# A change to a kernel

A Trainium2 kernel in Tile. Each change is traced through the code before it is run; then its result is given, and at the end why.

## The inputs

From the reference program:

~~~python
D_MODEL = 2048
BATCH = 1
SEQ = 512
DEPTH = 1
CONV_WIDTH = D_MODEL // 2
CONV_K = 3
HEAD_DIM = 128
ATTN_WIDTH = D_MODEL // 2
N_HEADS = ATTN_WIDTH // HEAD_DIM
D_FF = 4 * D_MODEL
BLOCK_Q = 128
EPS = 1e-6
SPLIT_SIZES = (CONV_WIDTH, CONV_WIDTH, CONV_WIDTH,
               ATTN_WIDTH, ATTN_WIDTH, ATTN_WIDTH,
               N_HEADS, D_MODEL, D_MODEL)
IN_COLS = sum(SPLIT_SIZES)
SPLIT_POINTS = tuple(int(v) for v in np.cumsum(SPLIT_SIZES)[:-1])
kernel_name = "hybrid_conv_fox_gated_block"
_drawn_inputs = setup_inputs
def setup_inputs(seed: int = 0) -> dict:
    key = jax.random.key(seed)
    ks = jax.random.split(key, 14)
    nrm = jax.random.normal
    x = nrm(ks[0], (BATCH, SEQ, D_MODEL), jnp.float32)
    g_mix = 1.0 + 0.02 * nrm(ks[1], (DEPTH, D_MODEL), jnp.float32)
    w_in = nrm(ks[2], (DEPTH, D_MODEL, IN_COLS), jnp.float32) * D_MODEL ** -0.5
    b_f = 2.0 + 0.5 * nrm(ks[3], (DEPTH, N_HEADS), jnp.float32)
    b_gate = 0.02 * nrm(ks[4], (DEPTH, 2 * D_MODEL), jnp.float32)
    conv_w = nrm(ks[5], (DEPTH, CONV_K, CONV_WIDTH), jnp.float32) * CONV_K ** -0.5
    w_conv_out = nrm(ks[6], (DEPTH, CONV_WIDTH, D_MODEL), jnp.float32) * CONV_WIDTH ** -0.5
    w_attn_out = nrm(ks[7], (DEPTH, ATTN_WIDTH, D_MODEL), jnp.float32) * ATTN_WIDTH ** -0.5
    w_mix_out = nrm(ks[8], (DEPTH, D_MODEL, D_MODEL), jnp.float32) * D_MODEL ** -0.5
    g_mlp = 1.0 + 0.02 * nrm(ks[9], (DEPTH, D_MODEL), jnp.float32)
    w_ff1 = nrm(ks[10], (DEPTH, D_MODEL, D_FF), jnp.float32) * D_MODEL ** -0.5
    w_ff2 = nrm(ks[11], (DEPTH, D_FF, D_MODEL), jnp.float32) * D_FF ** -0.5
    g_final = 1.0 + 0.02 * nrm(ks[12], (D_MODEL,), jnp.float32)
    return {"x": x, "g_mix": g_mix, "w_in": w_in, "b_f": b_f, "b_gate": b_gate,
            "conv_w": conv_w, "w_conv_out": w_conv_out, "w_attn_out": w_attn_out,
            "w_mix_out": w_mix_out, "g_mlp": g_mlp, "w_ff1": w_ff1, "w_ff2": w_ff2,
            "g_final": g_final}
def setup_inputs(seed=0):
    import zlib
    import numpy as np
    out = dict(_drawn_inputs(seed))
    spreads = {}
    factors = {'g_mix': 2.867, 'b_gate': 8.0, 'g_mlp': 11.716, 'g_final': 8.474}
    for name, (base, spread) in spreads.items():
        noise = np.random.default_rng([zlib.crc32(name.encode()), seed]).standard_normal(out[name].shape)
        drawn = base * np.exp(spread * noise) if base else spread * noise
        out[name] = __import__('jax').numpy.asarray(drawn.astype(out[name].dtype))
    for name, factor in factors.items():
        out[name] = (out[name] * factor).astype(out[name].dtype)
    return out
~~~

## The kernel

This version passes the check below. Parts that the changes do not touch are left out, as marked.

~~~python
from contextlib import ExitStack
import concourse.bass as bass
import concourse.tile as tile
from concourse import mybir
from concourse._compat import with_exitstack
from concourse.masks import make_identity
F32 = mybir.dt.float32
F32R = mybir.dt.float32r
BF16 = mybir.dt.bfloat16
AF = mybir.ActivationFunctionType
ALU = mybir.AluOpType
AX = mybir.AxisListType
P = 128
S = 512
D = 2048
KT = D // P
NT = S // P
HS = S // 2
CW = D // 2
CT = CW // P
AW = D // 2
NH = AW // P
DFF = 4 * D
EPS = 1e-6
NEG = -1.0e30
COL_K, COL_Q = 3 * CW + AW, 3 * CW
COL_AV = 3 * CW + 2 * AW
COL_F = COL_AV + AW
COL_GC = COL_F + NH
COL_GA = COL_GC + D
VW = AW // 4
V1W = (AW // 2 + NH) // 2
QSCALE = float(P) ** -0.5
WBUF, SHIFT, PAD = 33 * 64, 16, 16
ORDER = ("A11", "A12", "S4", "S2", "S3", "S1", "A22")
PLACE = {"A11": 0, "A12": 1, "S4": 2, "S2": 3, "S1": 4, "S3": 5, "A22": 6}
@with_exitstack
def tile_hybrid_block(ctx: ExitStack, tc, x, g_mix, w_in, b_f, b_gate, conv_w, w_conv_out,
# ... lines 39 to 43 left out
    const = ctx.enter_context(tc.tile_pool(name="const", bufs=1))
    stat = ctx.enter_context(tc.tile_pool(name="stat", bufs=2))
    main = ctx.enter_context(tc.tile_pool(name="main", bufs=1))
    pp = ExitStack()
    psum = pp.enter_context(tc.tile_pool(name="psum", bufs=1, space=bass.MemoryType.PSUM, reuse_waits="tile"))
    dram = ctx.enter_context(tc.tile_pool(name="dram", bufs=1, space=bass.MemoryType.DRAM))
    def phase(name):
        return tc.tile_pool(name=name, bufs=1, reuse_waits="tile")
    def bank(i, name):
        return psum.tile([P, S], F32, tag=f"p{i}", name=name)
    def pair(i, dt, name):
        return main.tile([P, 2, D], dt, tag=f"t{i}", name=name)
    def otile(shape, name, dt=F32):
        return main.tile(shape, dt, tag="o", name=name, bufs=5)
    v_d = dram.tile([NT, P, AW], F32, name="v_d")
    kq_d = dram.tile([2, NH, P, S], F32, name="kq_d")
    z_d = dram.tile([3, CT, P, S], F32, name="z_d")
    g_d = dram.tile([2, KT, P, S], F32, name="g_d")
    ys_d = dram.tile([P, 2, CT // 2, 7, HS], F32, name="ys_d")
    held_d = dram.tile([4, P, S], F32, name="held_d")
    a_d = dram.tile([CT, P, S], F32, name="a_d")
    x1_d = dram.tile([NT, P, D], F32, name="x1_d")
    s_d = [dram.tile([P, 2, 4, 7, HS], F32, name=f"s_d{i}") for i in range(DFF // 1024)]
    warm = const.tile([P, 1], F32, name="warm")
    nc.vector.memset(warm, 0.0)
    nc.scalar.activation(out=warm, in_=warm, func=AF.Square)
    ident = const.tile([P, P], F32, name="ident")
    make_identity(nc, ident)
    mhalf = const.tile([P, 1], F32, name="mhalf")
    nc.gpsimd.memset(mhalf, -0.5)
    NV = 4 * KT + 3 * CT
    cols = const.tile([P, NV], F32, name="cols")
    bf = const.tile([P, NH], F32, name="bf")
    fl = const.tile([P, NT, NH], F32, name="fl")
    gmixT, gmlpT = cols[:, 0:KT], cols[:, KT:2 * KT]
    bgT = cols[:, 2 * KT:4 * KT]
    cwT = cols[:, 4 * KT:]
    def split(src, hi, lo, one=1.0):
        nc.scalar.activation(out=hi, in_=src, func=AF.Copy, scale=one)
        nc.vector.tensor_tensor(out=lo, in0=src, in1=hi.bitcast(F32), op=ALU.subtract)
    def sub(out, a, b):
        nc.vector.tensor_tensor(out=out, in0=a, in1=b, op=ALU.subtract)
    def add(out, a, b):
        nc.vector.tensor_tensor(out=out, in0=a, in1=b, op=ALU.add)
    def parts(shape, at=0):
        q, w = shape[1:]
        return tuple(main.tile([P, WBUF], F32R, tag=tag, name=tag, bufs=2)[:, at:at + q * w]
                     .rearrange("p (q c) -> p q c", q=q) for tag in ("th", "tl"))
    otile([P, 2, V1W], "lay")
    for i in range(4):
        main.tile([P, KT // 2, V1W], F32, tag=f"x{i}", name="lay")
    main.tile([P, PAD], F32, tag="pad", name="lay")
# ... lines 96 to 98 left out
    for i in range(8):
        bank(i, "lay")
    def mm_cols(ps, Sx, hi, lo, first, extra=None):
        ps = ps[0].rearrange("p (j s) -> p j s", j=2)
        nq = hi.shape[1]
        for part in range(2):
            for q in range(nq):
# ... lines 106 to 111 left out
                for j in range(2):
                    o, js = ps[:, j, :], slice(j * P, (j + 1) * P)
                    if part == 0:
                        nc.tensor.matmul(o, hi[:, q, js], Sh, start=first and q == 0 and j == 0, stop=False,
                                         skip_group_check=True)
                        nc.tensor.matmul(o, hi[:, q, js], Sl, start=False, stop=False, skip_group_check=True)
                    else:
                        nc.tensor.matmul(o, lo[:, q, js], Sh, start=False, stop=q == nq - 1, skip_group_check=True)
    def mm_rows(ps, Sx, hi, lo, first, blocks=range(2)):
        nq, w = hi.shape[1], hi.shape[2]
        for b in blocks:
            o = ps[b][:, :w] if len(ps) == 2 else ps[0][:, b * w:(b + 1) * w]
            begin = first and (b == 0 or len(ps) == 2)
            ts = slice(b * P, (b + 1) * P)
            for part in range(2):
                for q in range(nq):
                    Sh, Sl = (e[:, ts] for e in Sx(q))
                    if part == 0:
                        nc.tensor.matmul(o, Sh, hi[:, q, :], start=begin and q == 0, stop=False, skip_group_check=True)
                        nc.tensor.matmul(o, Sl, hi[:, q, :], start=False, stop=False, skip_group_check=True)
                    else:
                        nc.tensor.matmul(o, Sh, lo[:, q, :], start=False, stop=q == nq - 1, skip_group_check=True)
    def moving(t):
        return lambda q: (t[:, 0, q, :], t[:, 1, q, :])
    free, later = [0, 1, 2, 3], []
    class Group:
        def __init__(self, view, c1, c2, w, ST, mm, banks, put, scale=1.0, extra={}):
            self.extra = extra
            self.view, self.cs, self.w, self.ST, self.mm, self.banks = view, (c1, c2), w, ST, mm, banks
            self.put, self.scale, self.at = put, scale, {}
            self.nq = view.shape[0] // (2 * P)
        def load(self, i, j):
            t = main.tile([P, self.nq, self.w], F32, tag=f"x{free[0]}", name=f"x{i}{j}")
            self.at[i, j] = free.pop(0)
            c = self.cs[j]
            src = self.view[:, c:c + self.w].rearrange("(q two p) c -> two p q c", two=2, p=P)
            nc.sync.dma_start(out=t, in_=src[i])
            return t
        def acc(self, which):
            return [bank(i, which) for i in self.banks["abcd".index(which)]]
        def run(self, ps, n, src, first):
            hi, lo = parts([P, self.nq, self.w], SHIFT if self.w == HS else 0)
            split(src, hi, lo)
            if n in self.extra:
                self.mm(ps, self.ST(n), hi, lo, first, self.extra[n])
            else:
                self.mm(ps, self.ST(n), hi, lo, first)
        def snap(self, ps, scale=1.0):
            s = otile([P, 2, self.w], "o")
            if len(ps) == 1:
                nc.scalar.activation(out=s, in_=ps[0][:, :2 * self.w].rearrange("p (b c) -> p b c", b=2), func=AF.Copy,
                                     scale=scale)
            else:
                for b in range(2):
                    nc.scalar.activation(out=s[:, b, :], in_=ps[b][:, :self.w], func=AF.Copy, scale=scale)
            return s
        def plus(self, s, ps, scale=1.0):
            if len(ps) == 1:
                pairs = [(s, ps[0][:, :2 * self.w].rearrange("p (b c) -> p b c", b=2))]
            else:
                pairs = [(s[:, b, :], ps[b][:, :self.w]) for b in range(2)]
            for o, p in pairs:
                if scale == 1.0:
                    add(o, p, o)
                else:
                    nc.vector.scalar_tensor_tensor(out=o, in0=p, scalar=scale, in1=o, op0=ALU.mult, op1=ALU.add)
        def done(self, *ij):
            free.append(self.at.pop(ij))
        def head(self, keep=False, between=lambda: None, order=((0, 0), (1, 0)), rows=lambda i: None):
            X = self.X = {}
# ... lines 182 to 190 left out
            self.plus(s1, b)
            if not keep:
                self.done(0, 0)
                self.done(1, 0)
            self.put(0, 0, s1)
        def quarters(self, *order):
            X = self.X if self.at else {}
            for ij in order:
                if ij not in self.at:
                    X[ij] = self.load(*ij)
            return X
        def tail(self):
            X = self.quarters((0, 1), (1, 1))
# ... lines 204 to 230 left out
        def tail2(self):
            X = self.quarters((0, 1), (0, 0), (1, 1), (1, 0))
# ... lines 233 to 260 left out
    def eights(t, w=S):
        return tuple(t[:, e].rearrange("p (k s) -> p k s", s=w) for e in range(2))
    def wchunk(view, k0, c0, slot):
        raw = main.tile([P, 4, S], F32, tag=f"x{slot}", name="raw")
        nc.sync.dma_start(out=raw, in_=view[k0 * P:(k0 + 4) * P, c0:c0 + S].rearrange("(q p) c -> p q c", p=P))
        hi, lo = parts([P, 4, S])
        split(raw, hi, lo)
        return hi, lo
    turns, cycle = [0], [0, 3, 2]
    def slot():
        turns[0] += 1
        return cycle[turns[0] % 3]
    def gemm_t(view, kt, c0, act, banks, consume):
        ps = [bank(i, "pt") for i in banks]
        for k0 in range(0, kt, 4):
            hi, lo = wchunk(view, k0, c0, slot())
            for j in range(4):
                js = slice(j * P, (j + 1) * P)
                for q in range(4):
                    k = k0 + q
                    xh, xl = act(k)
                    nc.tensor.matmul(ps[j], hi[:, q, js], xh, start=k == 0, stop=False)
                    nc.tensor.matmul(ps[j], hi[:, q, js], xl, start=False, stop=False)
                    nc.tensor.matmul(ps[j], lo[:, q, js], xh, start=False, stop=k == kt - 1)
        for j in range(4):
            consume(j, ps[j])
    def mm3(ps, xh, xl, hi, lo, first, last):
        nc.tensor.matmul(ps, xh, hi, start=first, stop=False)
        nc.tensor.matmul(ps, xh, lo, start=False, stop=False)
        nc.tensor.matmul(ps, xl, hi, start=False, stop=last)
    def gemm_n(view, kt, c0, act, banks, consume, toks=range(NT), between={}):
        ps = {t: bank(i, "pn") for t, i in zip(toks, banks)}
        for k0 in range(0, kt, 4):
            hi, lo = wchunk(view, k0, c0, slot())
            for t in toks:
                for q in range(4):
                    xh, xl = act(k0 + q, t)
                    mm3(ps[t], xh, xl, hi[:, q, :], lo[:, q, :], k0 + q == 0, k0 + q == kt - 1)
            between.get(k0 // 4, lambda: None)()
        for t in toks:
            consume(t, ps[t])
    def rstd_of(part, both=False):
        v = stat.tile([P, 1], F32, tag="v", name="v")
        nc.vector.tensor_reduce(out=v, in_=part, axis=AX.X, op=ALU.add)
        r = stat.tile([P, 1], F32, tag="r", name="r")
        nc.gpsimd.tensor_tensor(out=r, in0=v, in1=mhalf, op=ALU.pow)
        return (v, r) if both else r
    def square_part(src, part, junk):
        nc.scalar.activation(out=junk, in_=src, func=AF.Square, scale=D ** -0.5, accum_out=part)
    class Quarters:
        def __init__(self, ph, gT):
            self.gT = gT
            self.ST = {}
            for n in ("A11", "A12"):
                self.tiles(n)
            self.h1 = self.quad(pair(PLACE["S1"], F32, "h1"))
            self.h2 = self.quad(ph.tile([P, 2, D], F32, tag="h", name="h2"))
            self.H = {(0, 0): self.h1[:, 1], (1, 0): self.h1[:, 0], (0, 1): self.h2[:, 1], (1, 1): self.h2[:, 0]}
        def moving(self, n):
            return moving(self.ST[n])
        def quad(self, t):
            return t.rearrange("p e (q s) -> p e q s", q=KT // 2)
        def tiles(self, n):
            self.ST[n] = self.quad(pair(PLACE[n], F32R, n))
        def put(self, n, src, ts=slice(0, HS), one=1.0):
            split(src[:, :, ts], self.ST[n][:, 0, :, ts], self.ST[n][:, 1, :, ts], one)
        def turn(self, ts, cs, dgs, banks):
            n = S // (P * len(ts))
            out = []
            for c, i in zip(range(cs.start, cs.stop, n), banks):
                pt = bank(i, "ptr").rearrange("p (k s) -> p k s", k=n)
                for k in range(n):
                    for e, t in enumerate(ts):
                        nc.tensor.matmul(pt[:, k, e * P:(e + 1) * P], xin[t][:, (c + k) * P:(c + k + 1) * P], dgs[t],
                                         start=True, stop=True)
                out.append((c, pt))
            return out
        def gained(self, t, turned):
            i, ts = t // 2, slice(t % 2 * P, (t % 2 + 1) * P)
            for c, pt in turned:
                p2 = pt.rearrange("p (q two) b -> p two q b", two=2)
                g2 = self.gT[:, c:c + 4].rearrange("p (q two) -> p two q", two=2)
                for par in range(2):
                    nc.vector.tensor_tensor(out=self.H[i, par][:, c // 2:c // 2 + 2, ts], in0=p2[:, par],
                                            in1=g2[:, par].unsqueeze(2).to_broadcast([P, 2, P]), op=ALU.mult)
        def gained_both(self, i, turned):
            for c, pt in turned:
                for k in range(2):
                    o, g = self.H[i, k][:, c // 2, :], self.gT[:, c + k:c + k + 1]
                    if c % 4:
                        nc.vector.tensor_scalar(out=o, in0=pt[:, k, :], scalar1=g, scalar2=None, op0=ALU.mult)
                    else:
                        nc.scalar.activation(out=o, in_=pt[:, k, :], func=AF.Copy, scale=g)
        def sums(self):
            H = self.H
            add(H[1, 1], H[1, 0], H[1, 1])
            sub(H[1, 0], H[0, 0], H[1, 0])
            sub(H[0, 0], H[1, 1], H[0, 0])
            sub(H[0, 1], H[0, 1], H[0, 0])
            for n, h in (("S4", (0, 1)), ("S2", (0, 0)), ("S3", (1, 0)), ("S1", (1, 1))):
                self.tiles(n)
                self.put(n, H[h])
# ... lines 363 to 366 left out
    def load_rows(t, n, queues):
        w = D // n
        for i in range(n):
            queues[i % len(queues)].dma_start(out=xin[t][:, i * w:(i + 1) * w], in_=x[t * P:(t + 1) * P, i * w:(i + 1) * w])
    load_rows(0, 4, (nc.sync,))
    load_rows(1, 2, (nc.sync,))
    rows = main.tile([NV, P], F32, tag="x3", name="rows")
# ... lines 374 to 382 left out
    ss1 = const.tile([P, NT, 5], F32, name="ss1")
# ... lines 384 to 387 left out
    dgs = {t: main.tile([P, WBUF], F32, tag="th", name="dg", bufs=2)[:, :P] for t in (1, 0)}
    dgs.update((t, dg2[:, t % 2 * P:(t % 2 + 1) * P]) for t in (2, 3))
    def squares(t, n):
        w = D // n
        for i in range(n):
            square_part(xin[t][:, i * w:(i + 1) * w], ss1[:, t, i:i + 1], junk[:, i * w:(i + 1) * w])
    def factors_of(ts):
        n = len(ts)
        v, r = (stat.tile([P, 2], F32, tag=f"{k}2", name=k) for k in "vr")
        t = slice(ts[0], ts[0] + n)
        nc.gpsimd.tensor_tensor(out=v[:, :n], in0=ss1[:, t, 0], in1=ss1[:, t, 4], op=ALU.add)
        nc.gpsimd.tensor_tensor(out=r[:, :n], in0=v[:, :n], in1=mhalf.to_broadcast([P, n]), op=ALU.pow)
        for k, t in enumerate(ts):
            nc.scalar.activation(out=dgs[t], in_=ident, func=AF.Copy, scale=r[:, k:k + 1])
    nc.vector.memset(ss1[:, 2:4, 0:1], 1.0)
    squares(0, 4)
    nc.vector.tensor_scalar(out=dgs[0], in0=ident, scalar1=rstd_of(ss1[:, 0, :]), scalar2=None, op0=ALU.mult)
    Q1.gained(0, Q1.turn((0,), range(0, KT), dgs, (0, 1, 2, 5)))
    Q1.put("A11", Q1.H[0, 0], slice(0, P))
# ... lines 407 to 412 left out
    def store_v(c0, w):
        def put(i, j, v):
            c = c0 + j * w
            n = min(w, AW - c)
            nc.gpsimd.dma_start(out=v_d[2 * i:2 * i + 2, :, c:c + n].rearrange("t p c -> p t c"), in_=v[:, :, :n])
            if n < w:
                add(fl[:, 2 * i:2 * i + 2, :], v[:, :, n:], bf.unsqueeze(1).to_broadcast([P, 2, NH]))
        return put
    def store_kq(hp):
        def put(i, j, v):
            nc.gpsimd.dma_start(out=kq_d[j, 2 * hp:2 * hp + 2, :, i * HS:(i + 1) * HS].rearrange("b p c -> p b c"), in_=v)
        return put
# ... lines 425 to 427 left out
    def kq(hp, banks):
        return Group(w_in, COL_K + hp * HS, COL_Q + hp * HS, HS, Q1.moving, mm_cols, banks, store_kq(hp), QSCALE,
                     extra={"S3": "first"})
    def steady(n):
        return ((2 + n % 2,), (3 - n % 2,), (0,), (1,))
    def whole(g):
        g.head(True)
        g.tail2()
# ... lines 436 to 453 left out
    def at(name, shape=None, dt=F32):
        return pb.tile(shape or [P, S], dt, tag="at", name=name, bufs=6)
    fa = const.tile([P, NT, NH], F32, name="fa")
# ... lines 457 to 459 left out
    lf = const.tile([P, NT, NH], F32, name="lf")
    nc.vector.tensor_scalar(out=lf, in0=fl, scalar1=0.0, scalar2=None, op0=ALU.min)
    nc.vector.tensor_tensor(out=lf, in0=lf, in1=fa, op=ALU.subtract)
    ut = at("ut")
# ... lines 464 to 466 left out
    pc = bank(4, "pc")
    for t in range(NT):
        nc.tensor.matmul(pc[:NH, t * P:], lf[:, t, :], ut[:, :S - t * P], start=(t == 0), stop=(t == NT - 1))
    ncT = at("ncT", [NH, S])
    nc.vector.tensor_scalar(out=ncT, in0=pc[:NH, :], scalar1=-1.0, scalar2=None, op0=ALU.mult)
    pcn = bank(5, "pcn")
    for t in range(NT):
        nc.tensor.transpose(pcn[:, t * NH:(t + 1) * NH], ncT[:, t * P:(t + 1) * P], ident[:NH, :NH])
    cn = const.tile([P, NT, NH], F32, name="cn")
    nc.vector.tensor_scalar(out=cn.rearrange("p t h -> p (t h)"), in0=pcn[:, :NT * NH], scalar1=-1.0, scalar2=None,
                            op0=ALU.mult)
    identb = const.tile([P, P], BF16, name="identb")
    nc.vector.tensor_copy(identb, ident)
    maskb = const.tile([P, P], BF16, name="maskb")
# ... lines 481 to 483 left out
    cparts = pb.tile([96, S], BF16, name="cparts")
    nc.gpsimd.memset(cparts, 0.0)
    c1 = at("c1", [NH, S])
    nc.vector.tensor_copy(cparts[0:NH, :], ncT)
    nc.vector.tensor_tensor(out=c1, in0=ncT, in1=cparts[0:NH, :], op=ALU.subtract)
    nc.vector.tensor_copy(cparts[32:32 + NH, :], c1)
    c1b = at("c1b", [NH, S], BF16)
    nc.vector.tensor_copy(c1b, c1)
    c2 = at("c2", [NH, S])
    nc.vector.tensor_tensor(out=c2, in0=c1, in1=c1b, op=ALU.subtract)
    nc.vector.tensor_copy(cparts[64:64 + NH, :], c2)
    sel = pb.tile([96, NH, P], BF16, name="sel")
    nc.gpsimd.memset(sel, 0.0)
    nc.vector.memset(warm, 1.0)
    for b in range(3):
        nc.scalar.activation(out=sel[32 * b:32 * b + NH, :, :], in_=identb[0:NH, 0:NH].unsqueeze(2).to_broadcast([NH, NH, P]),
                             func=AF.Copy, scale=warm[0:NH, :])
    mt = [0]
    def m1(name):
        mt[0] += 1
        return bank(4 + mt[0] % 4, name)
    def attend(h):
        kT, qT = at("kT"), at("qT")
        nc.sync.dma_start(out=kT, in_=kq_d[0, h])
        nc.sync.dma_start(out=qT, in_=kq_d[1, h])
        vv = at("vv", [P, NT, P])
        nc.sync.dma_start(out=vv, in_=v_d[:, :, h * P:(h + 1) * P].rearrange("t p c -> p t c"))
        o = bank(4, "o")
        for qi in range(NT):
            n = (qi + 1) * P
            qs = slice(qi * P, n)
            sc = bank(5 + 2 * (qi % 2), "sc")
            nc.tensor.matmul(sc[:, :n], qT[:, qs], kT[:, :n], start=True, stop=False)
            nc.tensor.matmul(sc[:, :n], sel[:, h, :], cparts[:, :n], start=False, stop=False)
            nc.tensor.matmul(sc[:, qs], identb, maskb, start=False, stop=True)
            nm = stat.tile([P, 1], F32, tag="nm", name="nm")
            nc.vector.tensor_reduce(out=nm, in_=sc[:, :n], axis=AX.X, op=ALU.max, negate=True)
            bias = stat.tile([P, 1], F32, tag="bias", name="bias")
            nc.vector.scalar_tensor_tensor(out=bias, in0=nm, scalar=cn[:, qi, h:h + 1], in1=cn[:, qi, h:h + 1],
                                           op0=ALU.subtract, op1=ALU.add)
            p = at("p")
            sm = stat.tile([P, 1], F32, tag="sm", name="sm")
            nc.scalar.activation(out=p[:, :n], in_=sc[:, :n], func=AF.Exp, bias=bias, accum_out=sm)
            rs = stat.tile([P, 1], F32, tag="rs", name="rs")
            nc.vector.reciprocal(out=rs, in_=sm)
            nc.vector.tensor_scalar(out=p[:, :n], in0=p[:, :n], scalar1=rs, scalar2=None, op0=ALU.mult)
            tp = bank(6, "tp")
            for ki in range(qi + 1):
                nc.tensor.transpose(tp[:, ki * P:(ki + 1) * P], p[:, ki * P:(ki + 1) * P], ident)
            pt = at("pt")
            nc.vector.tensor_copy(pt[:, :n], tp[:, :n])
            for ki in range(qi + 1):
                nc.tensor.matmul(o[:, qs], vv[:, ki, :], pt[:, ki * P:(ki + 1) * P], start=(ki == 0), stop=(ki == qi))
        ov = at("ov")
        nc.scalar.activation(out=ov, in_=o, func=AF.Copy)
        nc.gpsimd.dma_start(out=a_d[h], in_=ov)
    begin = [const.tile([P, 1], F32, name=f"begin{q}") for q in range(CT // 2)]
    for b in begin:
        nc.vector.memset(b, 1.0)
    def conv_load(q):
        tiles = []
        for e in range(2):
            t = {n: pq.tile([P, S], F32, tag=f"{n}{e}", name=n) for n in ("cb", "cc", "cv")}
            for k, n in enumerate(("cb", "cc", "cv")):
                nc.gpsimd.dma_start(out=t[n], in_=z_d[k, 2 * q + e])
            t["u"] = pq.tile([P, S + 2], F32, tag=f"u{e}", name="u")
            tiles.append(t)
        return tiles
    def conv_sums(q, tiles):
        nc.vector.memset(begin[q], 1.0)
        for e, t in enumerate(tiles):
            f, u, y = 2 * q + e, t["u"], t["cv"]
            nc.gpsimd.memset(u[:, 0:2], 0.0)
            nc.vector.scalar_tensor_tensor(out=u[:, 2:], in0=t["cv"], scalar=begin[q], in1=t["cc"], op0=ALU.mult,
                                           op1=ALU.mult)
            w = [cwT[:, i * CT + f:i * CT + f + 1] for i in range(3)]
            nc.vector.tensor_scalar(out=y, in0=u[:, 0:S], scalar1=w[0], scalar2=None, op0=ALU.mult)
            for i in (1, 2):
                nc.vector.scalar_tensor_tensor(out=y, in0=u[:, i:S + i], scalar=w[i], in1=y, op0=ALU.mult, op1=ALU.add)
            nc.vector.tensor_tensor(out=y, in0=t["cb"], in1=y, op=ALU.mult)
        even, odd, s13, s24 = tiles[0]["cv"], tiles[1]["cv"], tiles[0]["cc"], tiles[0]["cb"]
        a11, a21, a12, a22 = even[:, :HS], even[:, HS:], odd[:, :HS], odd[:, HS:]
        add(s13[:, :HS], a21, a22)
        sub(s13[:, HS:], a11, a21)
        sub(s24[:, :HS], s13[:, :HS], a11)
        sub(s24[:, HS:], a12, s24[:, :HS])
        for t, h, n, w in ((even, tiles[0]["u"], 0, HS), (odd, tiles[1]["u"], 1, S), (s13, tiles[1]["cc"], 3, S),
                           (s24, tiles[1]["cb"], 5, S)):
            split(t[:, :w], h[:, :w].bitcast(F32R), t[:, :w])
            for e, o in enumerate((h, t)):
                nc.gpsimd.dma_start(out=ys_d[:, e, q, n:n + w // HS], in_=o[:, :w].rearrange("p (n s) -> p n s", s=HS))
    def apart(i, name="S4", row=4):
        spare = bank(i, "spare")
        def extra(q, Sh, h):
            if q == row:
                nc.tensor.matmul(spare[:, :192], h[:, :P], Sh[:, :192], start=True, stop=True)
        return {name: extra}
    n = 0
    for g in (4, 2, 0, 5, 3, 1):
        def put_z(i, j, v, g=g):
            f = 4 * (g % 2) + 2 * j
            nc.gpsimd.dma_start(out=z_d[g // 2, f:f + 2, :, i * HS:(i + 1) * HS].rearrange("b p c -> p b c"), in_=v)
        if n < NH // 2:
            for h in (2 * n, 2 * n + 1):
                attend(h)
        whole(Group(w_in, g * S, g * S + HS, HS, Q1.moving, mm_cols, steady(n), put_z,
                    extra={} if n < NH // 2 else {"A11": "first", **apart(4, "S2", 0)}))
        n += 1
    ph.close()
    ph = ExitStack()
    pq = ph.enter_context(phase("pq"))
    for f in range(0, KT, 2):
        q = f // 4 if f % 4 == 0 else None
        if q is not None:
            tiles = conv_load(q)
        def put_g(i, j, v, f=f, q=q):
            one = 1.0 if q is None or (i, j) != (1, 1) else begin[q]
            for b in range(2):
                k = j * KT + f + b
                nc.scalar.activation(out=v[:, b, :], in_=v[:, b, :], func=AF.Sigmoid, bias=bgT[:, k:k + 1], scale=one)
            nc.gpsimd.dma_start(out=g_d[j, f:f + 2, :, i * HS:(i + 1) * HS].rearrange("b p c -> p b c"), in_=v)
        whole(Group(w_in, COL_GC + f * P, COL_GA + f * P, HS, Q1.moving, mm_cols, steady(n), put_g,
                    extra=apart(4, "S2", 0)))
        if q is not None:
            conv_sums(q, tiles)
        n += 1
    YS = {}
    def load_y(t, names, at):
        for e in range(2):
            nc.gpsimd.dma_start(out=t[:, e].bitcast(F32), in_=ys_d[:, e, :, at:at + len(names)])
        for e, n in enumerate(names):
            YS[n] = moving(t[:, :, :, e])
    for place, names, first in ((0, ("A11", "A12"), 0), (1, ("S1", "S3"), 3), (5, ("S2", "S4"), 5)):
        load_y(main.tile([P, 2, CT // 2, 2, HS], F32R, tag=f"t{place}", name="ys"), names, first)
    ph.close()
    ph = ExitStack()
    pc_ = ph.enter_context(phase("pc"))
    load_y(pc_.tile([P, 2, CT // 2, 1, HS], F32R, tag="y22", name="ys"), ("A22",), 2)
    cycle[:], turns[0] = [i for i in free if i != 1], 2
    def attention():
        r = []
        for i, place in enumerate((cycle[2], 1)):
            raw = main.tile([P, 4, S], F32, tag=f"x{place}", name="araw")
            nc.sync.dma_start(out=raw, in_=a_d[4 * i:4 * i + 4].rearrange("k p s -> p k s"))
            hi, lo = eights(pair((3, 2)[i], F32R, "act"))
            split(raw, hi, lo)
            r.append((hi, lo))
        return lambda k: tuple(e[:, k % 4, :] for e in r[k // 4])
    class Columns(Group):
        def load(self, i, j):
            if (1 - i, j) not in self.at:
                self.at[i, j] = main.tile([P, 2, self.nq, self.w], F32, tag=f"x{slot()}", name=f"y{j}")
            else:
                self.at[i, j] = self.at[1 - i, j]
            t, c = self.at[i, j][:, i], self.cs[j]
            src = self.view[:, c:c + self.w].rearrange("(q two p) c -> two p q c", two=2, p=P)
            nc.sync.dma_start(out=t, in_=src[i])
            return t
        def done(self, *ij):
            self.at.pop(ij)
    M, held = {}, {}
    def conv_out(c, banks):
        gates = {}
        for i, j in ((0, 0), (1, 1), (0, 1), (1, 0)):
            gates[i, j] = pc_.tile([P, 2, HS], F32, tag="hg", name="gates", bufs=4)
            k = 4 * c + 2 * j
            nc.gpsimd.dma_start(out=gates[i, j], in_=g_d[0, k:k + 2, :, i * HS:(i + 1) * HS].rearrange("k p s -> p k s"))
        if c < 3:
            held[c] = main.tile([P, 4, S], F32, tag="x1", name="held")
        def put(i, j, v):
            ts = slice(i * HS, (i + 1) * HS)
            o = held[c][:, 2 * j:2 * j + 2, ts] if c < 3 else v
            nc.vector.tensor_tensor(out=o, in0=v, in1=gates[i, j], op=ALU.mult)
            if c == 3:
                nc.gpsimd.dma_start(out=held_d[2 * j:2 * j + 2, :, ts].rearrange("k p s -> p k s"), in_=o)
        whole(Columns(w_conv_out, c * S, c * S + HS, HS, YS.get, mm_cols, tuple((b,) for b in banks), put,
                      extra={"A11": "first", "S3": "first"}))
    def attn_out(c, banks):
        if c == 3:
            held[c] = main.tile([P, 4, S], F32, tag="x1", name="held")
            nc.sync.dma_start(out=held[c], in_=held_d.rearrange("k p s -> p k s"))
        def cons_at(j, ps, held=held[c], c=c):
            g = otile([P, S], "gt")
            nc.sync.dma_start(out=g, in_=g_d[1, 4 * c + j])
            nc.vector.tensor_tensor(out=g, in0=ps, in1=g, op=ALU.mult)
            add(g, g, held[:, j, :])
            k = 4 * c + j
            for p in range(2):
                hi, lo = M[p, k // 8]
                split(g[:, p * HS:(p + 1) * HS], hi[:, k % 8, :], lo[:, k % 8, :])
        gemm_t(w_attn_out, CT, c * S, aact, banks, cons_at)
    lower, upper = range(4), range(4, 8)
    aact = attention()
    turns[0] = 2
    M[0, 0], M[1, 0] = (eights(pair(i, F32R, "m"), HS) for i in (4, 6))
    for c in (0, 1):
        conv_out(c, lower)
        attn_out(c, upper)
    conv_out(2, lower)
    conv_out(3, upper)
    M[0, 1] = eights(pair(5, F32R, "m"), HS)
    ph.close()
    ph = ExitStack()
    pc_ = ph.enter_context(phase("pm"))
    M[1, 1] = eights(pc_.tile([P, 2, D], F32R, tag="h", name="m"), HS)
    attn_out(2, lower)
    attn_out(3, upper)
    ss2 = const.tile([P, NT, 5], F32, name="ss2")
    nc.vector.memset(ss2[:, :, 4:5], EPS)
    def rows_block(*at):
        t = main.tile([P, 2, 2, S], F32, tag="x1", name="x1")
        for e, (i, c) in enumerate(at):
            nc.gpsimd.dma_start(out=t[:, e], in_=x[i * HS:(i + 1) * HS, c * S:(c + 1) * S].rearrange(
                "(t p) c -> p t c", p=P))
            X1[i, c] = t[:, e]
    def mact(k, t):
        hi, lo = M[t // 2, k // 8]
        ts = slice(t % 2 * P, (t % 2 + 1) * P)
        return hi[:, k % 8, ts], lo[:, k % 8, ts]
    def add_into(c):
        def f(t, ps):
            xs = X1[t // 2, c][:, t % 2, :]
            add(xs, ps, xs)
            square_part(xs, ss2[:, t, c:c + 1], ps)
            if t % 2:
                i = t // 2
                nc.gpsimd.dma_start(out=x1_d[2 * i:2 * i + 2, :, c * S:(c + 1) * S].rearrange("t p c -> p t c"),
                                    in_=X1[i, c])
        return f
    class Blocks:
        def __init__(self):
            self.T, self.at, self.F = {}, {}, {}
            for c in (0, 1):
                self.piece(2 * c, [(n, c) for n in ("A11", "A12", "A22", "S1")])
                self.piece(2 * c + 1, [("S2", c), ("S4", c), ("S3", c), ("A22", c + 2)])
        def piece(self, k, names):
            t = main.tile([P, 4, 2, 2, HS], F32R, tag=f"t{k}", name="ST")
            self.T[k] = t
            for e, name in enumerate(names):
                self.at[name] = (k, e)
        def moving(self, n):
            def f(q):
                k, e = self.at[n, q // 2]
                return self.T[k][:, e, 0, q % 2, :], self.T[k][:, e, 1, q % 2, :]
            return f
        def put(self, name, c, src):
            k, e = self.at[name, c]
            split(src, self.T[k][:, e, 0], self.T[k][:, e, 1])
        def turn(self, i, c, banks=(6, 7)):
            self.F[i, c] = [bank(b, "ptr").rearrange("p (two s) -> p two s", two=2) for b in banks]
            for q, pt in enumerate(self.F[i, c]):
                for par in range(2):
                    k = 2 * q + par
                    for t in range(2):
                        nc.tensor.transpose(pt[:, par, t * P:(t + 1) * P], X1[i, c][:, t, k * P:(k + 1) * P], ident)
        def gained(self, i, c):
            up, down = otile([P, 2, HS], "up"), otile([P, 2, HS], "down")
            for q, pt in enumerate(self.F[i, c]):
                for par, o in enumerate((up, down)):
                    k = 4 * c + 2 * q + par
                    nc.scalar.activation(out=o[:, q, :], in_=pt[:, par, :], func=AF.Copy, scale=gmlpT[:, k:k + 1])
            self.F[i, c] = up, down
        def split_banks(self, c):
            for par, name in enumerate(("A11", "A12")):
                k, e = self.at[name, c]
                for q, pt in enumerate(self.F[0, c]):
                    hi, lo = (self.T[k][:, e, h, q, :] for h in range(2))
                    g = gmlpT[:, 4 * c + 2 * q + par:4 * c + 2 * q + par + 1]
                    nc.scalar.activation(out=hi, in_=pt[:, par, :], func=AF.Copy, scale=g)
                    nc.vector.scalar_tensor_tensor(out=lo, in0=pt[:, par, :], scalar=g, in1=hi.bitcast(F32), op0=ALU.mult,
                                                   op1=ALU.subtract)
        def split_first(self, c):
            self.put("A11", c, self.F[0, c][0])
            self.put("A12", c, self.F[0, c][1])
        def sums(self, c):
            (a11, a12), (a21, a22) = self.F[0, c], self.F[1, c]
            self.put("A22", c, a22)
            add(a22, a21, a22)
            self.put("S1", c, a22)
            sub(a21, a11, a21)
            self.put("S3", c, a21)
            sub(a11, a22, a11)
            self.put("S2", c, a11)
            sub(a12, a12, a11)
            self.put("S4", c, a12)
    X1 = {}
    rows_block((0, 0), (1, 0))
    gemm_n(w_mix_out, KT, 0, mact, range(4), add_into(0))
    rows_block((0, 1), (1, 1))
    Q2 = Blocks()
    def first(c):
        Q2.turn(0, c)
        Q2.gained(0, c)
        Q2.split_first(c)
    def second(c):
        Q2.turn(1, c)
        Q2.gained(1, c)
    gemm_n(w_mix_out, KT, S, mact, (4, 5, 0, 1), add_into(1), between={0: lambda: first(0), 1: lambda: second(0),
                                                                       2: lambda: Q2.sums(0)})
    rows_block((0, 2), (0, 3))
    gemm_n(w_mix_out, KT, 2 * S, mact, (2, 3), add_into(2), (0, 1),
           between={0: lambda: first(1), 1: lambda: second(1), 2: lambda: Q2.sums(1)})
    def first2():
        Q2.turn(0, 2)
        Q2.gained(0, 2)
    gemm_n(w_mix_out, KT, 3 * S, mact, (4, 5), add_into(3), (0, 1), between={0: first2})
    Q2.piece(4, [("A11", 2), ("A12", 2), ("A11", 3), ("A12", 3)])
    Q2.piece(5, [(n, 2) for n in ("S2", "S4", "S3", "S1")])
    def first3():
        Q2.turn(0, 3, (4, 5))
        rows_block((1, 2), (1, 3))
    gemm_n(w_mix_out, KT, 2 * S, mact, (0, 1), add_into(2), (2, 3),
           between={0: first3, 1: lambda: Q2.split_first(2), 2: lambda: Q2.split_banks(3)})
    def sums2():
        Q2.sums(2)
        Q2.gained(0, 3)
    gemm_n(w_mix_out, KT, 3 * S, mact, (2, 3), add_into(3), (2, 3), between={0: lambda: second(2), 1: sums2})
    Q2.piece(6, [(n, 3) for n in ("S2", "S4", "S3", "S1")])
    def factors(common, r):
        ms = const.tile([P, NT], F32, name="ms")
        nc.vector.tensor_reduce(out=ms, in_=ss2, axis=AX.X, op=ALU.add)
        nc.gpsimd.tensor_tensor(out=r, in0=ms, in1=mhalf.to_broadcast([P, NT]), op=ALU.pow)
        ones = const.tile([P, P], F32, name="ones")
# ... lines 807 to 809 left out
        mean, back = (const.tile([P, 1], F32, name=n) for n in ("mean", "back"))
        nc.vector.tensor_reduce(out=mean, in_=pt[:, :NT], axis=AX.X, op=ALU.add)
        nc.gpsimd.tensor_tensor(out=common, in0=mean, in1=mhalf, op=ALU.pow)
        nc.vector.reciprocal(out=back, in_=common)
        nc.vector.tensor_scalar(out=r, in0=r, scalar1=back, scalar2=None, op0=ALU.mult)
        nc.vector.tensor_tensor(out=r, in0=r, in1=r, op=ALU.mult)
    held = []
    def put_u(g):
        quarters = {}
        def square(v, out):
            nc.scalar.activation(out=out, in_=v, func=AF.Square)
        def sums(j):
            r = pf.tile([P, 7, HS], F32, tag="r", name="r")
            if j == 0:
                nc.scalar.activation(out=r[:, 0:2], in_=held.pop(0), func=AF.Copy)
            else:
                square(quarters[0, j], r[:, 0:2])
            low = quarters[1, j]
# ... lines 828 to 833 left out
            h = pf.tile([P, 7, HS], F32R, tag="rh", name="rh")
# ... lines 835 to 839 left out
        def hold():
            c = pf.tile([P, 2, HS], F32, tag="c", name="c")
            square(quarters[0, 0], c)
            held.append(c)
        def put(i, j, v):
            nc.scalar.activation(out=v, in_=v, func=AF.Relu, scale=common)
            quarters[i, j] = v
            if (i, j) == (0, 0):
                later.append(hold)
            elif j == 0:
                later.append(lambda: sums(0))
            elif (0, 1) in quarters and (1, 1) in quarters:
                sums(1)
        return put
    def ff1(g, banks):
        return Group(w_ff1, g * S, g * S + HS, HS, Q2.moving, mm_cols, banks, put_u(g),
                     extra={"A12": "first", "S3": "first"} if g == 0 else apart(0, "S2", 0))
    ph.close()
    ph = ExitStack()
    pf = ph.enter_context(phase("pf"))
    n = turns[0] + 1
    free[:] = [cycle[(n + i) % 3] for i in range(3)] + [1]
    common, turned = const.tile([P, 1], F32, name="common"), const.tile([P, NT], F32, name="turned")
    def rest():
        second(3)
        factors(common, turned)
# ... lines 866 to 869 left out
    US = ((4, ("A11", "A12")), (5, ("S2", "S3")), (6, ("S1", "A22")), (2, ("S4",)))
    def load_sums(seg, ks, ST):
        for k in ks:
            place, names = US[k]
            t = main.tile([P, 2, 4, len(names), HS], F32R, tag=f"t{place}", name="us")
            for e in range(2):
                nc.gpsimd.dma_start(out=t[:, e].bitcast(F32), in_=s_d[seg][:, e, :, 2 * k:2 * k + len(names)])
            for e, n in enumerate(names):
                ST[n] = moving(t[:, :, :, e])
    for g in range(1, DFF // S):
        group = ff1(g, ((2 + 2 * (g % 2),), (3,), (1 if g < DFF // S - 1 else 2,), (7,)))
        group.head(True, order=((0, 0), (0, 1), (1, 0)))
        if g == DFF // S - 1:
# ... lines 883 to 891 left out
    pairs = ph.enter_context(tc.tile_pool(name="pairs", bufs=1, space=bass.MemoryType.PSUM, reuse_waits="tile"))
    xp = [pair(i, F32, "x1") for i in (0, 1)]
    x1 = [xp[t // 2][:, t % 2] for t in range(NT)]
    ss3 = const.tile([P, NT, 5], F32, name="ss3")
    nc.vector.memset(ss3[:, :, 4:5], EPS)
    NSEG, NW = DFF // 1024, 1024
    in_rows = set()
    def place(i, j, cg, e):
        t, c = 2 * i + e, 2 * cg + j
        return t, c, x1[t][:, c * S:(c + 1) * S]
    def onto_rows(i, j, cg, ps, e, r=None):
        t, c, xs = place(i, j, cg, e)
        nc.vector.scalar_tensor_tensor(out=xs, in0=ps[e], scalar=turned[:, t:t + 1] if r is None else r, in1=xs,
                                       op0=ALU.mult, op1=ALU.add)
    def finish(i, j, cg, ps, e):
        onto_rows(i, j, cg, ps, e)
        t, c, xs = place(i, j, cg, e)
        square_part(xs, ss3[:, t, c:c + 1], otile([P, S], "junk"))
    def gain(t, one):
        xs = x1[t][:, :2 * S]
        nc.vector.scalar_tensor_tensor(out=xs, in0=xs, scalar=one, in1=gf[:, :2 * S], op0=ALU.mult, op1=ALU.mult)
    class Final:
        def __init__(self, t):
            self.t, self.x = t, x1[t]
            self.v, self.r = rstd_of(ss3[:, t, :], both=True)
        def columns(self, c, q):
            cs = slice(c * S, (c + 1) * S)
            if c < 2:
                nc.scalar.activation(out=self.x[:, cs], in_=self.x[:, cs], func=AF.Copy, scale=self.r)
            else:
                nc.vector.scalar_tensor_tensor(out=self.x[:, cs], in0=self.x[:, cs], scalar=self.r, in1=gf[:, cs],
                                               op0=ALU.mult, op1=ALU.mult)
            q.dma_start(out=out[self.t * P:(self.t + 1) * P, cs], in_=self.x[:, cs])
        def all(self):
            self.columns(0, nc.sync)
            self.columns(3, nc.sync)
            self.columns(1, nc.scalar)
            self.columns(2, nc.sync)
    def residual(i, j, cg):
        c = 2 * cg + j
        old = pg.tile([P, 2, S], F32, tag="old", name="old", bufs=2)
        nc.gpsimd.dma_start(out=old, in_=x1_d[2 * i:2 * i + 2, :, c * S:(c + 1) * S].rearrange("t p c -> p t c"))
        for e in range(2):
            t, _, xs = place(i, j, cg, e)
            nc.vector.scalar_tensor_tensor(out=xs, in0=xs, scalar=turned[:, t:t + 1], in1=old[:, e], op0=ALU.mult,
                                           op1=ALU.add)
        in_rows.add((i, j, cg))
    def banks2(i, name):
        return tuple(pairs.tile([P, S], F32, tag=f"q{i}{e}", name=name) for e in range(2))
    def unit(seg, cg, ST):
# ... lines 942 to 945 left out
        X, at = {}, {}
        end = seg == NSEG - 1 and cg == 1
        for i, j in ((0, 1), (1, 1), (0, 0), (1, 0)) if end else ((0, 0), (1, 0), (0, 1), (1, 1)):
            at[i, j] = free.pop(0)
            t = main.tile([P, 4, S], F32, tag=f"x{at[i, j]}", name=f"y{i}{j}")
# ... lines 951 to 954 left out
        def run(ps, n, src, first):
            hi, lo = parts([P, 4, S])
            split(src, hi, lo)
            mm_rows(ps, ST[n], hi, lo, first)
        last = seg == NSEG - 1
        begun = set()
        def into(i, j, ps, end=False):
            for e in range(2):
                xs = place(i, j, cg, e)[2]
                if last and end:
                    finish(i, j, cg, ps, e)
                elif seg == 0 and (i, j) not in begun:
                    nc.scalar.activation(out=xs, in_=ps[e], func=AF.Copy)
                elif (i, j, cg) in in_rows:
                    onto_rows(i, j, cg, ps, e)
                else:
                    add(xs, ps[e], xs)
            begun.add((i, j))
        t2 = main.tile([P, 4, S], F32, tag="t3", name="t2")
        if end:
            one = const.tile([P, 1], F32, name="one")
            nc.vector.tensor_copy(one, turned[:, 0:1])
            sub(t2, X[1, 1], X[0, 1])
            run(a, "A11", X[0, 0], True)
            onto_rows(0, 0, cg, a, 1)
            onto_rows(0, 0, cg, a, 0, one)
            nc.vector.memset(one, 1.0)
            run(d, "S3", t2, True)
            sub(X[0, 0], X[0, 1], X[0, 0])
# ... lines 984 to 988 left out
            for t in (2, 3):
                gain(t, one)
            run(d, "A22", X[0, 1], False)
            into(1, 0, d, True)
            run(a, "S1", X[0, 0], False)
            into(1, 1, a, True)
            p4 = (main.tile([P, 4, S], F32R, tag="t3", name="th4"),
                  main.tile([P, 4, S], F32R, tag=f"x{at[0, 1]}", name="tl4"))
            split(X[1, 1], *p4)
            for t in (2, 3):
                Final(t).all()
            p2 = parts([P, 4, S])
            split(X[1, 0], *p2)
            for t in (0, 1):
                gain(t, one)
            for e in range(2):
                mm_rows(b, ST["A12"], *p2, False, (e,))
# ... lines 1006 to 1036 left out
    for seg in range(NSEG):
        ST = us0
        if seg > 0:
            ST = {}
            load_sums(seg, range(4), ST)
        if seg == 1:
            gf = pg.tile([P, D], F32, tag="h", name="gf")
# ... lines 1044 to 1047 left out
_INS = ['x', 'g_mix', 'w_in', 'b_f', 'b_gate', 'conv_w', 'w_conv_out', 'w_attn_out', 'w_mix_out', 'g_mlp',
        'w_ff1', 'w_ff2', 'g_final']
_OUTS = [((1, 512, 2048), 'float32')]
def kernel(**inputs):
# ... lines 1052 to 1058 left out
    for name in _INS:
        a = _np.ascontiguousarray(inputs[name])
        arrays[f"in_{name}_dram"] = a
        args.append(nc.dram_tensor(f"in_{name}_dram", a.shape, _mybir.dt.from_np(a.dtype), kind="ExternalInput").ap())
    for i, (shape, dtype) in enumerate(_OUTS):
        dt = _mybir.dt.from_np(_np.dtype(dtype))
        args.append(nc.dram_tensor(f"out_{i}_dram", shape, dt, kind="ExternalOutput").ap())
# ... lines 1066 to 1071 left out
~~~

## The check

Each version is built for the chip and then run in the instruction-level simulator with its race detector on. The run must end, and the outputs must be finite and agree with the reference within bounds. A version can fail by a data race, a semaphore race, a deadlock, NaN or inf, wrong values, a read of memory that it has not written, or a refusal by the build. The simulator fills memory that was never written with NaN and refuses most reads of bytes that still belong to an earlier tile. Tile gives a tile its slot at its first write; tiles of one tag take their slots in the order in which the code first writes them, while other ready work may be reordered; a deadlock over slots is found when the kernel is built. The race detector takes semaphore waits and drains, with what follows from them, as order. Queue order serves between TensorE's matmuls and transposes, except in the row-tile case below; on another engine it does not order a compute instruction's write after an earlier compute instruction's read, whatever the distance. It also counts as data races, when nothing orders them, two engines on one PSUM bank and 32-partition quadrant, reads included; two matmuls from different row tiles of one tiling mode into one bank and quadrant; and two Pool instructions in which different Q7 cores both read or both write the same 16 partitions, the cores being counted from each operand's start partition. A wait on an engine's compute instruction covers its earlier compute instructions. Most reads of SBUF or PSUM bytes last written under another tensor's name are refused, padding included.

## Change 1, to the kernel above

~~~diff
--- before.py
+++ after.py
@@ -597,7 +597,7 @@
         if q is not None:
             tiles = conv_load(q)
         def put_g(i, j, v, f=f, q=q):
-            one = 1.0 if q is None or (i, j) != (1, 1) else begin[q]
+            one = 1.0 if q is None or (i, j) != ((1, 1) if q < 3 else (0, 0)) else begin[q]
             for b in range(2):
                 k = j * KT + f + b
                 nc.scalar.activation(out=v[:, b, :], in_=v[:, b, :], func=AF.Sigmoid, bias=bgT[:, k:k + 1], scale=one)
@@ -626,7 +626,7 @@
             raw = main.tile([P, 4, S], F32, tag=f"x{place}", name="araw")
             nc.sync.dma_start(out=raw, in_=a_d[4 * i:4 * i + 4].rearrange("k p s -> p k s"))
             hi, lo = eights(pair((3, 2)[i], F32R, "act"))
-            split(raw, hi, lo)
+            split(raw, hi, lo, lag)
             r.append((hi, lo))
         return lambda k: tuple(e[:, k % 4, :] for e in r[k // 4])
     class Columns(Group):
@@ -642,24 +642,30 @@
         def done(self, *ij):
             self.at.pop(ij)
     M, held = {}, {}
+    lag = const.tile([P, 1], F32, name="lag")
+    nc.vector.memset(lag, 1.0)
     def conv_out(c, banks):
         gates = {}
         for i, j in ((0, 0), (1, 1), (0, 1), (1, 0)):
             gates[i, j] = pc_.tile([P, 2, HS], F32, tag="hg", name="gates", bufs=4)
             k = 4 * c + 2 * j
             nc.gpsimd.dma_start(out=gates[i, j], in_=g_d[0, k:k + 2, :, i * HS:(i + 1) * HS].rearrange("k p s -> p k s"))
-        if c < 3:
+        far = c in (0, 3)
+        if not far:
             held[c] = main.tile([P, 4, S], F32, tag="x1", name="held")
         def put(i, j, v):
             ts = slice(i * HS, (i + 1) * HS)
-            o = held[c][:, 2 * j:2 * j + 2, ts] if c < 3 else v
-            nc.vector.tensor_tensor(out=o, in0=v, in1=gates[i, j], op=ALU.mult)
-            if c == 3:
+            o = v if far else held[c][:, 2 * j:2 * j + 2, ts]
+            if (c, i, j) == (0, 0, 0):
+                nc.vector.scalar_tensor_tensor(out=o, in0=v, scalar=lag, in1=gates[i, j], op0=ALU.mult, op1=ALU.mult)
+            else:
+                nc.vector.tensor_tensor(out=o, in0=v, in1=gates[i, j], op=ALU.mult)
+            if far:
                 nc.gpsimd.dma_start(out=held_d[2 * j:2 * j + 2, :, ts].rearrange("k p s -> p k s"), in_=o)
         whole(Columns(w_conv_out, c * S, c * S + HS, HS, YS.get, mm_cols, tuple((b,) for b in banks), put,
                       extra={"A11": "first", "S3": "first"}))
     def attn_out(c, banks):
-        if c == 3:
+        if c in (0, 3):
             held[c] = main.tile([P, 4, S], F32, tag="x1", name="held")
             nc.sync.dma_start(out=held[c], in_=held_d.rearrange("k p s -> p k s"))
         def cons_at(j, ps, held=held[c], c=c):
@@ -673,11 +679,12 @@
                 split(g[:, p * HS:(p + 1) * HS], hi[:, k % 8, :], lo[:, k % 8, :])
         gemm_t(w_attn_out, CT, c * S, aact, banks, cons_at)
     lower, upper = range(4), range(4, 8)
-    aact = attention()
-    turns[0] = 2
     M[0, 0], M[1, 0] = (eights(pair(i, F32R, "m"), HS) for i in (4, 6))
     for c in (0, 1):
         conv_out(c, lower)
+        if c == 0:
+            nc.vector.memset(lag, 1.0)
+            aact = attention()
         attn_out(c, upper)
     conv_out(2, lower)
     conv_out(3, upper)
~~~

### Trace

1. The diff, hunk by hunk.
- `put_g`: for `q == 3` the scale `begin[q]` moves from the (1,1) quarter to the (0,0) quarter.
- `attention`: `split(raw, hi, lo, lag)`, so the ScalarE copy into tags t3 and t2 takes a [P,1] scale.
- New const tile `lag` with a VectorE memset to 1.0.
- `conv_out`: `far = c in (0, 3)`. Column block 0 now goes through `held_d` in DRAM, and put (0,0,0) uses `scalar_tensor_tensor` with `lag`.
- `attn_out`: for c 0 and 3, `held[c]` (tag x1) is loaded from `held_d`.
- The call site: `aact = attention()` and a second memset of `lag` move between `conv_out(0)` and `attn_out(0)`; `turns[0] = 2` is removed.

2. `put_g`. The loop has f = 0,2,…,14, with q = 0,1,2,3 at f = 0,4,8,12 and None elsewhere. `q is None or …` stops before `q < 3` can see None. For q = 3, quarter (0,0) is finished in `head` by `self.put(0, 0, s1)`, so the read of `begin[3]` does happen. Its value is 1.0 from `for b in begin: nc.vector.memset(b, 1.0)`. The later `nc.vector.memset(begin[q], 1.0)` in `conv_sums` writes 1.0 behind that ScalarE read, an ordinary cross-engine write after read for which Tile emits the wait. Could an earlier `conv_sums(3)` overwrite something? It touches pq tiles, whose loads were traced before it, and `ys_d`; each of those accesses is tracked. Only the pacing moves: the conv result never depended on which quarter released it.

3. The names. `attention` reads `lag` when called, after `lag = const.tile(...)` has run, and `aact` is assigned at c = 0 before the first `attn_out`. `conv_out(0)` does not use `aact`.

4. `lag` as an operand. In the split it is `nc.scalar.activation(out=hi, in_=src, func=AF.Copy, scale=one)`; the Trainium skill's ScalarE page allows scale as an immediate or a per-partition pointer. The shapes are raw [P,4,S] and `eights(pair(...))`, also [P,4,512]. In put, `scalar_tensor_tensor(out=o, in0=v, scalar=lag, in1=gates[i, j])` has v [P,2,256], gates [P,2,256] and lag [P,1], all fp32 in SBUF from partition 0. The VectorE page's hazard of two inputs starting in different quadrants therefore does not arise. Multiplying by 1.0 leaves values unchanged.

5. Ordering on `lag`. The accesses are memset (VectorE), read by put (VectorE), memset (VectorE), then reads by two ScalarE copies. Is the second memset ordered after the put read, given that queue order does not serve for a write after a read here? The tile is tracked, so Tile records this write after read and produces the wait or drain that it needs, and the ScalarE reads depend on the second memset. The purpose is that attention's copy starts after put (0,0) of block 0. Put (0,0) depends on Columns loads, `YS` tiles and gates, none of which needs `act`; no cycle runs through `lag`.

6. Slots. `cycle[:], turns[0] = [...], 2` already sets turns to 2, and `attention` never calls `slot()`. The removed reset was therefore redundant. `conv_out(0)` makes one tile per j in `Columns.load`, because the other i reuses it: turns 3 gives cycle[0], turns 4 gives cycle[1]. `attention` then takes x{cycle[2]} and x1. `attn_out(0)` has kt = 8, two chunks: turns 5 gives cycle[2], turns 6 gives cycle[0]. The cycle[2] chunk follows araw, which ends at its own split. Block 1 continues with turns 7 and 8, cycle[1] and cycle[2], as before. No slot is requested ahead of a holder whose last use is traced later.

7. Tag x1. `cycle` leaves out 1, so `conv_out(0)` does not take x1. First writes run: araw for i = 1, `held[0]` by its DMA, `held[1]` by the first put of block 1, `held[2]`, `held[3]`. Araw ends at `split`. `held[0]` ends at the last `cons_at` of `attn_out(0)`, traced before block 1. Could `held[0]`'s load on the sync queue block a load that frees x1? Araw's load is traced earlier and its split waits for `lag`, itself and the slots of `t3` and `t2`. The chain is put (0,0), memset, split, `held[0]` load, `cons_at`: all backward edges.

8. Tags t3 and t2. `pair((3,2)[i], F32R, "act")` follows the S2 and S4 quarters, whose readers ended with the gate loop. The ys tiles use t0, t1 and t5, and M uses t4 and t6. Moving the first write later crosses no other user of t2 or t3.

9. `held_d`. At c = 0, the four puts write `held_d[2*j:2*j+2, :, ts]` for j 0,1 and both 256-column halves, covering all four planes. `held_d.rearrange("k p s -> p k s")` then reads the whole into [P,4,S], so plane 2j+b is `held[:, 2j+b, :]`, as `cons_at` indexes it. Do the c = 3 writes, on the gpsimd queue, overtake the c = 0 read on sync? The DMA page of the Trainium skill states that only the completion semaphore orders DMAs. `held_d` is a tile of the `dram` pool, so Tile tracks read after write at c = 0, write after read at c = 3, and read after write again for `attn_out(3)`.

10. In-place result. `o = v` changes v where block 0 formerly left it intact. `tail2` is partly left out. The in-place form is also what c = 3 runs through the same `whole(Columns(...))`, with the same class and order, and `put_g` likewise rewrites v. Those give right results only if nothing reads v as the unscaled sum after put. For c = 0 only the bank numbers differ from c = 3 (0–3 against 4–7). The v tile (tag "o", five buffers) is now held until its DMA finishes; that delays reuse without a forward dependency.

11. Space. Main: seven pairs 114688, th/tl 33792, o 5×2080 = 10400, x 4×8320 = 33280, pad 64, total 192224. The widest printed phase is pq: 12288 plus two u tiles of 2056 (2080 if padded to 32), at most 16448, giving 208672. Against about 212,800, about 4,100 remain. Printed const tiles at 32-byte granularity come to about 3104, stat to 8×2×32 = 512, and `lag` to 32: 3648, leaving about 500. Some const tiles may lie in left-out lines, so this is not exact, but the growth is one 32-byte tile.

12. PSUM and Pool. No bank assignment changes: for blocks 0 and 1 conv keeps 0–3 and attention 4–7. No new Pool compute instruction appears, only gpsimd DMAs of the form already used at c = 3.

13. Weighing. No certain fault was met. The riskiest new access is the second use of `held_d`, written at c = 0 and again at c = 3; it is closed by `nc.sync.dma_start(out=held[c], in_=held_d...)` acting on a tracked DRAM tile between the two writes. Small doubts remain over the unseen const tiles and the scheduling of the moved attention loads. The forecast is a pass.

Verdict before the run: it passes the check (chance of passing: 85 in 100).

### Result

The version passed the check. It also gave the right result on a Trainium2 chip.

## Why change 1 passed

A near version deadlocked:

~~~text
DeadlockException: Deadlock detected!
Tile araw_9680 (needed by I-9681, InstDMACopy from kernel.py::627) is waiting for a slot of tag 'x1' of pool 'main' (bufs=1); all of that tag's slots are held by held_9444.
Tile gates_10211 (needed by I-10212, InstDMACopy from kernel.py::652) is waiting for a slot of tag 'hg' of pool 'pc' (bufs=4); all of that tag's slots are held by gates_9829, gates_9831, gates_9833, gates_9835.
Tile raw_10125 (needed by I-10126, InstDMACopy from kernel.py::265) is waiting for a slot of tag 'x2' of pool 'main' (bufs=1); all of that tag's slots are held by y0_9838.
[cut]
~~~

From that version to this one:

~~~diff
--- before.py
+++ after.py
@@ -651,19 +651,20 @@
             k = 4 * c + 2 * j
             nc.gpsimd.dma_start(out=gates[i, j], in_=g_d[0, k:k + 2, :, i * HS:(i + 1) * HS].rearrange("k p s -> p k s"))
-        if c < 3:
+        far = c in (0, 3)
+        if not far:
             held[c] = main.tile([P, 4, S], F32, tag="x1", name="held")
         def put(i, j, v):
             ts = slice(i * HS, (i + 1) * HS)
-            o = held[c][:, 2 * j:2 * j + 2, ts] if c < 3 else v
+            o = v if far else held[c][:, 2 * j:2 * j + 2, ts]
             if (c, i, j) == (0, 0, 0):
                 nc.vector.scalar_tensor_tensor(out=o, in0=v, scalar=lag, in1=gates[i, j], op0=ALU.mult, op1=ALU.mult)
             else:
                 nc.vector.tensor_tensor(out=o, in0=v, in1=gates[i, j], op=ALU.mult)
-            if c == 3:
+            if far:
                 nc.gpsimd.dma_start(out=held_d[2 * j:2 * j + 2, :, ts].rearrange("k p s -> p k s"), in_=o)
         whole(Columns(w_conv_out, c * S, c * S + HS, HS, YS.get, mm_cols, tuple((b,) for b in banks), put,
                       extra={"A11": "first", "S3": "first"}))
     def attn_out(c, banks):
-        if c == 3:
+        if c in (0, 3):
             held[c] = main.tile([P, 4, S], F32, tag="x1", name="held")
             nc.sync.dma_start(out=held[c], in_=held_d.rearrange("k p s -> p k s"))
~~~

The place most easily broken is tag `x1`, which has `bufs=1`. `attention()` loads `araw` for i = 1 into `x1`, and its copy now takes `lag`, whose second memset must follow the put (0,0) of column block 0.

In the near version `held[0]` is also an `x1` tile, first written by that put, and its last readers are the `cons_at` calls of `attn_out(0)`. Those need the `act` tiles that `split(raw, hi, lo, lag)` makes from `araw`. So `araw` waits for `held`, and `held` waits for products of `araw`. The message names this pair: `araw_9680` waits for `x1`, "held by held_9444". The waits on `hg` and `x2` are likely consequences behind it.

Here `far = c in (0, 3)` with `o = v if far` sends block 0 to `held_d`, so `conv_out(0)` writes no `x1` tile ahead of `araw`. In `attn_out(0)`, `held[c]` takes `x1` by a DMA traced after `attention()`; `araw` frees the slot at its `split`, which needs only its load, `lag` and the slots of `t3` and `t2`, whose earlier readers ended with the gate loop. The rule comes from the code's tags and the message: a one-slot tag must not be held by a tile whose last reader needs the tile waiting for it. `held_d`'s two rounds are ordered as accesses to a tracked tile.

The trace in hindsight. Step 7 decided it: the first writes of `x1` run araw, then `held[0]`, and "all backward edges" is what the near version's message tests. Steps 5 and 9 close the ordering of `lag` and the reuse of `held_d`. Recounted, 114688 + 33792 + 10400 + 33280 + 64 = 192224, and 208672 leaves about 4,100 of about 212,800. One clause is false: step 10 says that for c = 0 "only the bank numbers differ from c = 3", but put (0,0) of block 0 is also a `scalar_tensor_tensor` with `lag`, as step 4 has it; the value is the same. Step 10 rested on `tail2`, partly left out, and argued by likeness to c = 3; step 11 left unseen const tiles open. The passing run settles the space doubt and the feared stall of the moved attention loads, and the chip's result was right too.

To carry over. When a load that takes a one-slot tag is moved behind another stage, list that tag's first writes in code order and check that no earlier holder's last reader needs what the moved load produces.
